# A change to a kernel

A Trainium2 kernel in Tile. Each change is traced through the code before it is run; then its result is given, and at the end why.

## The inputs

From the reference program:

~~~python
D_MODEL = 1024
BATCH = 1
SEQ = 512
DEPTH = 2
MLA_HEADS = 8
MLA_NOPE = 64
MLA_ROPE = 32
MLA_V = 64
Q_LORA = 384
KV_LORA = 256
MLA_WIDTH = MLA_HEADS * MLA_V
DIL_PAIRS = ((128, 1), (512, 4), (2048, 16))
DIL_GROUPS = 3
DIL_HEADS = 8
DIL_HD = 64
DIL_WIDTH = DIL_HEADS * DIL_HD
ROT_DIM = DIL_HD // 4
MIX_WIDTH = MLA_WIDTH + DIL_WIDTH
ROPE_THETA = 500000.0
Q_BLOCK = 128
EPS = 1e-6
IN_SPLITS = (Q_LORA, KV_LORA, MLA_ROPE, MLA_WIDTH, 3 * DIL_GROUPS * DIL_WIDTH, DIL_WIDTH)
IN_WIDTH = Q_LORA + KV_LORA + MLA_ROPE + MLA_WIDTH + 3 * DIL_GROUPS * DIL_WIDTH + DIL_WIDTH
GRID_W = 64
CTX_LEN = 256
N_Q_HEADS = 8
N_KV_HEADS = 2
HEAD_DIM = 64
Q_PER_KV = N_Q_HEADS // N_KV_HEADS
ATTN_WIDTH = N_Q_HEADS * HEAD_DIM
KV_WIDTH = N_KV_HEADS * HEAD_DIM
ROPE_THETA_2 = 10000.0
POOL_WINDOWS = (2, 4, 8, 16)
POOL_GROUP = 128
POOL_WIDTH = POOL_GROUP * len(POOL_WINDOWS)
SG_GROUPS = 4
SG_GROUP_WIDTH = 128
SG_CHUNK = 128
SG_WIDTH = SG_GROUPS * SG_GROUP_WIDTH
CONV_K = 3
def setup_inputs(seed=0):
    out = dict(first_inputs(seed))
    for name, value in second_inputs(seed + 1).items():
        if name != "x":
            out[name + "_2"] = value
    return out
def setup_inputs(seed=0):
    import zlib
    import numpy as np
    out = dict(_drawn_inputs(seed))
    spreads = {}
    factors = {'norm_g': 8.0,
     'q_norm_g': 8.0,
     'kv_norm_g': 8.0,
     'ctx_2': 5.451,
     'q_gain_2': 8.0,
     'k_gain_2': 8.0,
     'sg_gain_2': 4.651,
     'router_g_b_2': 20.897,
     'router_e_b_2': 22.484,
     'sg_b_2': 3.356}
    for name, (base, spread) in spreads.items():
        noise = np.random.default_rng([zlib.crc32(name.encode()), seed]).standard_normal(out[name].shape)
        drawn = base * np.exp(spread * noise) if base else spread * noise
        out[name] = __import__('jax').numpy.asarray(drawn.astype(out[name].dtype))
    for name, factor in factors.items():
        out[name] = (out[name] * factor).astype(out[name].dtype)
    return out
~~~

## The kernel

This version passes the check below. Parts that the changes do not touch are left out, as marked.

~~~python
import ml_dtypes
import numpy as np
import concourse.bass as bass
import concourse.tile as tile
from concourse import mybir
F32 = mybir.dt.float32
F32R = mybir.dt.float32r
BF16 = mybir.dt.bfloat16
I32 = mybir.dt.int32
U32 = mybir.dt.uint32
AF = mybir.ActivationFunctionType
ALU = mybir.AluOpType
AX = mybir.AxisListType
PSUM = bass.MemoryType.PSUM
DRAM = bass.MemoryType.DRAM
TAGS = {}
P = 128
S = 512
D = 1024
EPS = 1e-6
BIG = 1e30
DIL_SCALE = 64 ** -0.5
# ... lines 23 to 44 left out
    for L in range(2):
# ... lines 46 to 93 left out
        for L in range(2)
# ... lines 95 to 135 left out
    for L in range(2):
# ... lines 137 to 144 left out
def constants():
# ... lines 146 to 151 left out
    cd, sd = tables(S, 16, 500000.0)
    cl = np.arange(S).reshape(P, 4).T.reshape(-1)
# ... lines 154 to 158 left out
    cm, sm = tables(S, 32, 500000.0)
# ... lines 160 to 169 left out
    for r in range(4):
# ... lines 171 to 173 left out
        ok = (np.abs(key - (P * i + t)[:, None]) <= 64) & (key >= 0) & (key < S)
# ... lines 175 to 178 left out
    rows = S // 64
    half = 32
    inv2 = (np.float32(10000.0) ** (-np.arange(0, half, 2, dtype=np.float32) / np.float32(half))).astype(np.float32)
    row = np.repeat(np.arange(rows, dtype=np.float32), 64)
    colp = np.tile(np.arange(64, dtype=np.float32), rows)
    ang = np.stack([row[:, None] * inv2, colp[:, None] * inv2], axis=1)
# ... lines 185 to 187 left out
    tt = np.arange(S)
    ic = []
    for w in (2, 4, 8, 16):
        ic.append(1.0 / (np.clip(tt + w - w // 2, 0, S) - np.clip(tt - w // 2, 0, S)))
# ... lines 192 to 195 left out
    info = np.zeros((P, 4, 16, 3), np.float32)
    info[..., 0] = np.arange(P)[:, None, None]
    info[..., 1] = (P * np.arange(4) - 4096)[None, :, None]
    c["info"] = info.astype(bf)
    c["iota"] = np.tile(np.arange(P), (P, 1)).astype(bf)
    c["dil_mask"] = m.astype(bf)
    return c
LATE = ("v4", "sB", "gk", "ss8", "ss", *(f"rs_{c}{n}" for c in "vyhu" for n in "1n"))
# ... lines 204 to 228 left out
class K:
    def __init__(self, tc, ins, sb, ps, dr):
        self.tc, self.nc, self.I, self.sb, self.ps, self.dr = tc, tc.nc, ins, sb, ps, dr
# ... lines 232 to 235 left out
        self.of = {}
        self.mod = {}
        self.v4 = ("v4", 10)
        self.n = 0
        self.flip = 0
    def nm(self, s):
        self.n += 1
        return f"{s}_{self.n}"
    def t(self, shape, tag, bufs, dt=F32):
        pool = self.sb if tag in ("wraw", "whi", "wlo", "cath", "catl") else self.two if tag == "big" else self.of.get(tag, self.pool)
        if TAGS is not None:
            n = int(np.prod(shape[1:])) * (2 if dt == BF16 else 4)
            key = (pool.name, tag)
            TAGS[key] = max(TAGS.get(key, 0), n * bufs)
        return pool.tile(shape, dt, tag=tag, bufs=bufs, name=self.nm(tag))
    def phase(self, name, *groups):
        return Phase(self, name, groups)
    def const(self, key, shape, dt=F32, src=None):
        tl = self.sb.tile(shape, dt, tag="c_" + key, bufs=1, name="c_" + key)
        self.nc.sync.dma_start(tl, self.I[key] if src is None else src)
        return tl
    def arrive(self, halves=2):
        for _ in range(halves):
            if self.tail is not None:
# ... lines 260 to 270 left out
    def bank(self, tag, dt=F32):
        bufs = {"mm": 3, "s": 2, "pt": 2, "av": 1}[tag]
        return self.ps.tile([P, 512], dt, tag=tag, bufs=bufs, name=self.nm("ps" + tag))
# ... lines 274 to 277 left out
    def weights(self, src, off, n, gate=None, raw=None, sub=None, tag=None):
        nc = self.nc
        if raw is None:
            raw = self.raw(src, off, n)
        if gate is not None:
            m = gate.shape[-1]
            r3 = raw.rearrange("p (a b) -> p a b", b=m)
            nc.gpsimd.tensor_tensor(r3, r3, gate.unsqueeze(1).to_broadcast([P, n // m, m]), ALU.mult)
        hi = self.t([P, n], *(tag or ("whi", 3)), F32R)
        lo = self.t([P, n], *(tag or ("wlo", 3)), F32R)
        self.split_to(hi, lo, raw, sub)
        if self.extra is not None:
            next(self.extra, None)
        return hi, lo
    def mm3(self, out, lhs, rhs, first, last):
        mm = self.nc.tensor.matmul
        mm(out, lhs[0], rhs[0], start=first, stop=False)
        mm(out, lhs[0], rhs[1], start=False, stop=False)
        mm(out, lhs[1], rhs[0], start=False, stop=last)
    def fm(self, w, nk, rhs):
        acc = self.bank("mm")
        for c in range(nk):
            wc = (w[0][:, c * P : (c + 1) * P], w[1][:, c * P : (c + 1) * P])
            self.mm3(acc, wc, rhs[c], c == 0, c == nk - 1)
        return acc
    def copy(self, out, in_):
        self.flip ^= 1
        if self.flip:
            self.nc.scalar.activation(out, in_, AF.Copy)
        else:
            self.nc.vector.tensor_copy(out, in_)
    def rsqrt(self, ss, n, eps=True):
# ... lines 310 to 317 left out
        v.tensor_scalar(y.bitcast(I32), x.bitcast(I32), -0.5, float(0x5F3759DF), op0=ALU.mult, op1=ALU.add)
        v.tensor_scalar(h, x, -0.5, None, op0=ALU.mult)
        for _ in range(3):
# ... lines 321 to 327 left out
    def split_to(self, hi, lo, src, sub=None):
        self.nc.scalar.activation(hi, src, AF.Copy)
        (sub or self.nc.vector).tensor_tensor(lo, src, hi.bitcast(F32), ALU.subtract)
    def transpose_norm(self, xn, hT, i):
        nc = self.nc
        for q in range(2):
            pt = self.bank("pt")
# ... lines 335 to 339 left out
            ks = slice(4 * q, 4 * q + 4)
            self.split_to(hT[0][:, ks, c0 : c0 + P], hT[1][:, ks, c0 : c0 + P], src)
def run(g):
    for _ in g:
        pass
def weave(units, fill):
    total, done, j = sum(c for c, _ in fill), 0.0, 0
# ... lines 347 to 352 left out
def block1_layer(k, L, x, hT):
    nc, I, t, fm = k.nc, k.I, k.t, k.fm
    ident = k.ident
    if L:
        gB = t([P, D], "v4", 10)
# ... lines 358 to 362 left out
    def wc_weights(half):
        return [
            k.weights(I["wc"][L], half * 2688 + k0_ * 336, nk * 336, raw=raws[k0_ // 3] if half == 0 else None,
                      tag=("v4", 10) if half == 0 and k0_ < 6 else None)
            for k0_, nk in chunks
        ]
    def latents(half, i):
        acc = k.bank("mm")
        for c in range(8):
            w = wc[half][c // 3]
            o = (c % 3) * 336
            k.mm3(acc[:, 0:336], tok(c, slice(i * P, (i + 1) * P)),
                  (w[0][:, o : o + 336], w[1][:, o : o + 336]), c == 0, c == 7)
        k.copy(cts[i][:, half * 336 : (half + 1) * 336], acc[:, 0:336])
    wc = [wc_weights(0)] if L else []
    ctp = [t([P, 2, 672], "PT", 2) for _ in range(2)]
# ... lines 379 to 396 left out
    def qk(hp):
        out = qks[hp] = {}
        tiles = []
        R = []
        def block(b):
# ... lines 402 to 404 left out
            acc = fm(k.weights(I["wqk"][L], (hp * 6 + b) * 1024, 1024), 8, hfm)
            if (tt, g) == (1, 0):
# ... lines 407 to 410 left out
                nc.scalar.activation(body, acc, AF.Copy)
            else:
                dst = body = t([P, 512], "qk", 10)
                nc.scalar.activation(
                    dst.rearrange("p (r l) -> p r l", r=4),
                    acc.rearrange("p (l r) -> p r l", r=4),
                    AF.Copy,
                    scale=-DIL_SCALE if tt == 0 else 1.0,
# ... lines 419 to 424 left out
        def rope():
            dil_cs = t([P, 2, 512], "v4", 10)
            nc.sync.dma_start(dil_cs, I["dil_cs"])
            for j in range(2):
# ... lines 429 to 434 left out
                else:
                    for sl, perm in ((slice(0, 32), "p (r l) -> p r l"), (slice(32, 64), "p (r l) -> p l r")):
# ... lines 437 to 443 left out
    def vproj(half):
        vs = vss[half] = {}
        ws = {}
        def tile(g, i):
            if i == 0:
                base = (half * 3 + g) * 2048
                ws[g] = [k.weights(I["wv"][L], base + c * 1024, 1024) for c in range(2)]
                vs[g] = t([P, 4, 256], "v4", 10)
            acc = k.bank("mm")
            sl = slice(i, 512, 4) if g else slice(i * P, (i + 1) * P)
            for c in range(8):
                w, o = ws[g][c // 4], (c % 4) * 256
                k.mm3(acc[:, 0:256], tok(c, sl), (w[0][:, o : o + 256], w[1][:, o : o + 256]), c == 0, c == 7)
            if g:
                nc.scalar.activation(vs[g][:, i, :], acc[:, 0:256], AF.Copy, scale=0.5)
            else:
                for src, dst in ((0, 64), (64, 0)):
                    nc.scalar.activation(vs[g][dst : dst + 64, (i + (src > 0)) % 4, :], acc[src : src + 64, 0:256], AF.Copy, scale=0.5)
        return [(2.6, lambda g=g, i=i: tile(g, i)) for g in (1, 2, 0) for i in range(4)]
    def gate(which, hp):
        def step():
            acc = fm(k.weights(I["wg"][L], (which * 4 + hp) * 1024, 1024), 8, hfm)
            sg = gates[(which, hp)] = t([P, 512], "gc", 2)
            nc.scalar.activation(sg, acc, AF.Tanh, scale=0.5)
            nc.vector.scalar_tensor_tensor(sg, sg, 1.0, acc, op0=ALU.add, op1=ALU.mult)
        return [(5.1, step)]
    def wout(grp, ws=None):
        ws = ws or []
        def tile(i):
            if not ws:
                ws.extend(k.weights(I["wo"][L], grp * 2048 + n * 1024, 1024) for n in range(2))
            cat = cats[grp]
            for n in range(2):
                acc = k.bank("mm")
                for b in range(2):
                    cs = slice(i * P, (i + 1) * P)
                    w = ws[n]
                    k.mm3(acc, (cat[0][:, b, cs], cat[1][:, b, cs]),
                          (w[0][:, b * 512 : (b + 1) * 512], w[1][:, b * 512 : (b + 1) * 512]), b == 0, b == 1)
                xs = x[:, i, n * 512 : (n + 1) * 512]
                nc.vector.tensor_tensor(xs, acc, xs, ALU.add)
        return [(2.6, lambda i=i: tile(i)) for i in range(4)]
    def proj(hp):
        w = []
        def query():
            w.append(k.weights(I["wm"][L], 1792 + hp * 640, 640))
            qa = fm(w[0], 3, cT[0:3])
            for e in range(2):
                h = 2 * hp + e
                q = t([96, 512], "qk", 10)
                nc.scalar.activation(q[0:64, :], qa[e * 64 : e * 64 + 64, :], AF.Copy, scale=-MLA_SCALE)
# ... lines 495 to 505 left out
    def steps(fill):
        for _, s in fill:
# ... lines 508 to 514 left out
    for i in range(4):
        junk = t([P, 512], "pr", 3)
        nc.scalar.activation(junk[:, 0:384], cts[i][:, 0:384], AF.Square, scale=float(384 ** -0.5), accum_out=ss[:, i : i + 1])
        nc.scalar.activation(junk[:, 0:256], cts[i][:, 384:640], AF.Square, scale=float(256 ** -0.5), accum_out=ss[:, 4 + i : 5 + i])
# ... lines 519 to 528 left out
    def latent(b):
        pt = k.bank("pt")
        for i in range(4):
            nc.tensor.transpose(pt[:, i * P : (i + 1) * P], cts[i][:, b * P : (b + 1) * P], ident)
        c_ = t([P, 2, 512], "v4", 10, F32R)
        nc.scalar.activation(c_[:, 0, :], pt, AF.Copy, scale=gs[:, b : b + 1])
        nc.vector.scalar_tensor_tensor(c_[:, 1, :], pt, gs[:, b : b + 1], c_[:, 0, :].bitcast(F32), op0=ALU.mult, op1=ALU.subtract)
# ... lines 536 to 549 left out
    nc.vector.tensor_tensor(ko[:, :, 0:16], ko[:, :, 0:16], kt_, ALU.subtract)
# ... lines 551 to 553 left out
    pt = k.bank("pt")
# ... lines 555 to 559 left out
    w2 = k.weights(I["wm"][L], 768, 1024)
# ... lines 561 to 565 left out
    mcs = t([P, 2, 512], "v4", 10)
# ... lines 567 to 572 left out
    nc.vector.tensor_tensor(o1, o1, t1, ALU.subtract)
    nc.vector.tensor_tensor(o2, o2, t2, ALU.add)
    for half in range(2):
        v = t([P, 4, 256], "v4", 10)
        for i in range(4):
            acc = k.bank("mm")
            for c in range(2):
                o = half * 512 + c * 256
                ct = cT[3 + c]
                k.mm3(acc[:, 0:256], (ct[0][:, i * P : (i + 1) * P], ct[1][:, i * P : (i + 1) * P]),
                      (w2[0][:, o : o + 256], w2[1][:, o : o + 256]), c == 0, c == 1)
            nc.scalar.activation(v[:, i, :], acc[:, 0:256], AF.Copy, scale=0.5)
# ... lines 585 to 587 left out
    def softmax(pr, bias, src):
        l = t([P, 1], "l", 4)
        nc.scalar.activation(pr, src, AF.Exp, scale=-1.0, bias=bias, accum_out=l)
# ... lines 591 to 593 left out
    heads = [Head() for _ in range(16)]
    def scores(u):
# ... lines 596 to 599 left out
        rows = slice(e * 64, e * 64 + 64)
        if i == 0:
            hd.PT, hd.pr = t([P, 4, 512], "PT", 2), {}
        sp = k.bank("s")
        mn = t([P, 1], "mn", 4)
        cs = slice(i * P, (i + 1) * P)
# ... lines 606 to 611 left out
        else:
# ... lines 613 to 615 left out
            for j in range(4):
                nc.tensor.matmul(
                    sp[32 * j : 32 * j + 32, 0:256],
                    q0[rows, i * P + 32 * j : i * P + 32 * j + 32],
                    k0[rows, P * j : P * j + 256],
                    start=True, stop=True, tile_position=(e * 64, 32 * j),
                )
            nc.tensor.matmul(sp[:, 256:384], q1[rows, cs], k1[rows, cs], start=True, stop=True)
            nc.tensor.matmul(sp[:, 384:512], q2[rows, cs], k2[rows, cs], start=True, stop=True)
# ... lines 625 to 628 left out
    def transposed(u):
        h, i = u // 4, u % 4
        hd = heads[h]
        pt = k.bank("pt")
        for j in range(4):
            nc.tensor.transpose(pt[:, j * P : (j + 1) * P], hd.pr[i][:, j * P : (j + 1) * P], ident)
        if h < 8:
            dst = hd.PT[:, :, i * P : (i + 1) * P]
        else:
            dst = hd.PT[:, i, :].rearrange("p (j q) -> p j q", j=4)
        k.copy(dst, pt.rearrange("p (j q) -> p j q", j=4))
    def values(h):
        dil, hh = h // 8, h % 8
        e, hp = hh % 2, hh // 2
        rows = slice(e * 64, e * 64 + 64)
        if e == 0:
            k.av = k.bank("av")
        av, PT = k.av, heads[h].PT
        o = av[rows, :]
        hc = (hh % 4) * 64
        if not dil:
            for kt in range(4):
                nc.tensor.matmul(o, vm[hh // 4][:, kt, hc : hc + 64], PT[:, kt, :], start=kt == 0, stop=kt == 3)
        else:
            vs = vss[hh // 4]
            for g in (1, 2):
                for r in range(4):
                    nc.tensor.matmul(
                        o[:, r * P : (r + 1) * P],
                        vs[g][:, r, hc : hc + 64],
                        PT[:, r, (g + 1) * P : (g + 2) * P],
                        start=g == 1 and r == 0, stop=False,
                    )
            for i in range(4):
                for j in range(2):
                    nc.tensor.matmul(
                        o.rearrange("p (r l) -> p r l", r=4)[:, :, 32 * i : 32 * i + 32],
                        vs[0][:, (i + j) % 4, hc : hc + 64],
                        PT[:, :, j * P + 32 * i : j * P + 32 * i + 32],
                        start=False, stop=i == 3 and j == 1,
                    )
        if e == 1:
# ... lines 671 to 676 left out
            grp = 2 * dil + hp // 2
            if hp % 2 == 0:
                cats[grp] = (t([P, 2, 512], "cath", 1, F32R), t([P, 2, 512], "catl", 1, F32R))
            cat = cats[grp]
            k.split_to(cat[0][:, hp % 2, :], cat[1][:, hp % 2, :], sg)
    def unit(u):
        if u < 64:
            scores(u)
        if 2 <= u < 66:
            transposed(u - 2)
        if u >= 6 and (u - 3) % 4 == 3:
# ... lines 688 to 700 stand in the diff
    )
    steps(proj(0))
    steps(gate(0, 0))
    for w, fill in enumerate(fills):
        n = 8 if w < 7 else 11
        weave([lambda u=u: unit(u) for u in range(8 * w, 8 * w + n)], fill)
    if L:
        k.kvw = [k.weights(I["ew"], c * 1024, 1024) for c in range(2)]
    w3 = wout(3, [k.weights(I["wo"][L], 6144 + n * 1024, 1024, tag=("v4", 10) if n else None) for n in range(2)])
    def tail():
        for _, s in w3:
# ... lines 712 to 719 left out
def adaln(k, rows):
    nc, I, t = k.nc, k.I, k.t
    def cond(key):
        c = t([P, D], "sB" if key == "c" else "v4", 1 if key == "c" else 10)
        th = t([P, D], "v4", 10)
        nc.sync.dma_start(c, I[key].to_broadcast([P, D]))
        nc.scalar.activation(th, c, AF.Tanh, scale=0.5)
        nc.vector.scalar_tensor_tensor(c, th, 1.0, c, op0=ALU.add, op1=ALU.mult)
        return c
    for _ in range(8):
# ... lines 730 to 732 left out
    for L in range(2):
# ... lines 734 to 742 left out
        for j in (*range(16, 48), *range(16)):
# ... lines 744 to 747 left out
            if L == 0 and j < 16:
                junk = t([P, D], "v4", 10)
                nc.vector.tensor_tensor_reduce(junk, w, sC, 1.0, 0.0, ALU.mult, ALU.add, mcf[:, j : j + 1])
            nc.vector.tensor_tensor_reduce(w, w, sB, 1.0, 0.0, ALU.mult, ALU.add, mf[:, j : j + 1])
            yield
        nc.vector.scalar_tensor_tensor(mf, mf, 0.5, b, op0=ALU.mult, op1=ALU.add)
        if L == 0:
            nc.vector.scalar_tensor_tensor(mcf, mcf, 0.5, b[:, 0:16], op0=ALU.mult, op1=ALU.add)
            nc.vector.scalar_tensor_tensor(mc[:, 1, :], mc[:, 1, :], 1.0, g[:, 0, :], op0=ALU.add, op1=ALU.mult)
            crow = k.dr.tile([2, D], F32, name="crow")
            nc.gpsimd.dma_start(crow.rearrange("v (p j) -> p v j", p=P), mc)
            rows["ctx"] = crow
        for v, n in ((1, 0), (4, 1)):
            nc.vector.scalar_tensor_tensor(m[:, v, :], m[:, v, :], 1.0, g[:, n, :], op0=ALU.add, op1=ALU.mult)
# ... lines 762 to 767 stand in the diff
    return o
def rms(k, src, tag=None):
    xn = k.t([P, D], *(tag or k.v4))
    ss = k.t([P, 1], "ss", 2)
    k.nc.scalar.activation(xn, src, AF.Square, scale=float(D ** -0.5), accum_out=ss)
    return xn, k.rsqrt(ss, 1)
def modulated(k, src, A, sh, tag=None, add=None):
    xn, rs = rms(k, src, tag)
    k.nc.vector.scalar_tensor_tensor(xn, src, rs, A, op0=ALU.mult, op1=ALU.mult)
    (add or k.nc.vector).tensor_tensor(xn, xn, sh, ALU.add)
    return xn
def new_cat(k, last=False):
    if last:
        return (k.t([P, 2, 512], "cath", 1, F32R), k.t([P, 2, 512], "catl", 1, F32R))
    return (k.t([P, 2, 512], "cbth", 2, F32R), k.t([P, 2, 512], "cbtl", 2, F32R))
def wout2(k, src, grp, cat, x, g1B):
    ws = [k.weights(src, (grp * 2 + n) * 1024, 1024, gate=g1B[:, n * 512 : (n + 1) * 512]) for n in range(2)]
    def tiles():
        for i in range(4):
            for n in range(2):
                acc = k.bank("mm")
                for b in range(2):
                    cs = slice(i * P, (i + 1) * P)
                    w = ws[n]
                    k.mm3(acc, (cat[0][:, b, cs], cat[1][:, b, cs]),
                          (w[0][:, b * 512 : (b + 1) * 512], w[1][:, b * 512 : (b + 1) * 512]), b == 0, b == 1)
                xs = x[:, i, n * 512 : (n + 1) * 512]
                k.nc.vector.tensor_tensor(xs, acc, xs, ALU.add)
                yield
    return tiles()
def token_acc(k, ws, lhs, nk):
    acc = k.bank("mm")
    for c in range(nk):
        w = ws[c // 4]
        o = (c % 4) * 256
        k.mm3(acc[:, 0:256], lhs(c), (w[0][:, o : o + 256], w[1][:, o : o + 256]), c == 0, c == nk - 1)
    return acc
def tokmajor(k, ws, lhs, nk, dst):
    k.copy(dst, token_acc(k, ws, lhs, nk)[:, 0:256])
def hparts(hT):
    fmv = [(hT[0][:, c, :], hT[1][:, c, :]) for c in range(8)]
    def tok(i):
        sl = slice(i * P, (i + 1) * P)
        return lambda c: (hT[0][:, c, sl], hT[1][:, c, sl])
    return fmv, tok
def ctx_steps(k):
    nc, I, t = k.nc, k.I, k.t
    xs, aT, mods = {}, {}, []
    Tc = {}
    def norm(i):
        if i == 0:
            mods.extend((brow(k, k.rows["ctx"], 1), brow(k, k.rows["ctx"], 0)))
            Tc["gk"] = t([P, 64], "gk", 1)
            nc.sync.dma_start(Tc["gk"], I["qkg"][1:2, :].to_broadcast([P, 64]))
        xc = t([P, D], "v4", 10)
        nc.sync.dma_start(xc, I["ctx"][i * P : (i + 1) * P, :])
        xs[i] = modulated(k, xc, *mods)
    def transposed(i):
        aT[i] = [t([P, 8, P], "v4", 10, F32R) for _ in range(2)]
        k.transpose_norm(xs[i], aT[i], 0)
    def project(i):
        if i == 0:
            Tc["t"] = t([P, D], "v4", 10)[:, 0:512].rearrange("p (i n) -> p i n", i=2)
# ... lines 831 to 833 left out
        sq = t([P, D], "v4", 10)[:, 0:128]
        nc.scalar.activation(sq, T[:, i, 0:128], AF.Square, scale=0.125)
# ... lines 836 to 844 left out
    def keys():
        T = Tc["t"]
        pt = k.bank("pt")
        for i in range(2):
            nc.tensor.transpose(pt[:, i * P : (i + 1) * P], T[:, i, 0:128], k.ident)
        KcT = t([P, D], "v4", 10)[:, 0:256]
        nc.scalar.activation(KcT, pt[:, 0:256], AF.Copy)
# ... lines 852 to 854 left out
def twice(k, dst, src):
    for half in (slice(0, 64), slice(64, 128)):
        k.nc.scalar.activation(dst[0][half, :], src, AF.Copy)
        k.nc.vector.tensor_tensor(dst[1][half, :], src, dst[0][half, :].bitcast(F32), ALU.subtract)
def even_mixer(k, x, rows):
    nc, I, t = k.nc, k.I, k.t
    v, ident = nc.vector, k.ident
    hT = [t([P, 8, 512], "big", 2, F32R) for _ in range(2)]
    fgB = t([P, D], *k.v4)
    nc.sync.dma_start(fgB, I["final_g"].to_broadcast([P, D]))
    A, sh = brow(k, rows[0], 1), brow(k, rows[0], 0)
    def normed(i):
        xi, u, xn, ss = x[:, i, :], t([P, D], *k.v4), t([P, D], *k.v4), t([P, 2], "ss2", 2)
        nc.scalar.activation(xn, xi, AF.Square, scale=float(D ** -0.5), accum_out=ss[:, 0:1])
        v.tensor_tensor(u, xi, fgB, ALU.mult)
        nc.scalar.activation(xn, u, AF.Square, scale=float(D ** -0.5), accum_out=ss[:, 1:2])
# ... lines 871 to 876 left out
        nc.scalar.activation(xi, u, AF.Copy, scale=rs[:, 0:1])
# ... lines 878 to 888 left out
    g1B = t([P, D], *k.v4)
    nc.sync.dma_start(g1B, rows[0][2:3, :].to_broadcast([P, D]))
    T = [t([P, 640], "T", 4) for _ in range(4)]
    V = t([P, 4, P], "V", 1)
    ss = t([P, 40], "ss40", 1)
    def finish(h0, nh):
        hs = slice(h0 * 64, (h0 + nh) * 64)
        for i in range(4):
            sq = t([P, 768], "pr", 3)[:, 0 : nh * 64]
            nc.scalar.activation(sq, T[i][:, hs], AF.Square, scale=0.125)
# ... lines 899 to 905 left out
            r1, r2 = (t([P, 192], "r", 2)[:, 0 : nh * 32].rearrange("p (h a d) -> p h a d", h=nh, a=2) for _ in range(2))
# ... lines 907 to 910 left out
            v.tensor_tensor(x1, x1, r1, ALU.subtract)
# ... lines 912 to 916 left out
    def normal(i, xn):
        k.transpose_norm(xn, hT, i)
        acc = token_acc(k, k.kvw, tok(i), 8)
        k.copy(T[i][:, 0:128], acc[:, 0:128])
        k.copy(V[:, i, :], acc[:, 128:256])
# ... lines 922 to 928 left out
    def pool_means(b):
        acc = k.fm(k.weights(I["ew"], (6 + b) * 1024, 1024), 8, hfm)
        p = t([P, 640], *k.v4)
        nc.gpsimd.memset(p[:, 48:64], 0.0)
        nc.gpsimd.memset(p[:, 576:592], 0.0)
        nc.scalar.activation(p[:, 64:576], acc, AF.Copy)
        src, lag = p, [(-1, 0), (-1, 1), (-2, 2), (-4, 4)]
        margin = [0, 1, 3, 7]
        for lev in range(b + 1):
            dst = t([P, 640], *k.v4)
# ... lines 939 to 945 left out
        nc.gpsimd.tensor_tensor(p[:, 64:576], ic, p[:, 64:576], ALU.subtract)
        pooled[b] = p
    def pool_mix(b):
# ... lines 949 to 951 left out
        y = k.bank("mm")
        nc.tensor.matmul(y, pw[:, b * P : (b + 1) * P], pooled[b][:, 64:576], start=True, stop=True)
        hi, lo = cat[0][:, b % 2, :], cat[1][:, b % 2, :]
        nc.scalar.activation(hi, y, AF.Copy, scale=psc[:, b : b + 1])
        v.scalar_tensor_tensor(lo, y, psc[:, b : b + 1], hi.bitcast(F32), op0=ALU.mult, op1=ALU.subtract)
    def wout(grp):
        tiles = []
        def half(i):
            if i == 0:
                tiles.append(wout2(k, I["mo"][0], grp, cats[grp], x, g1B))
            next(tiles[0])
        return [(1.3, lambda i=i: half(i)) for i in range(8)]
    Qs, prs, PTs = {}, {}, {}
    def queries(hp):
        ptq = k.bank("pt")
        for i in range(4):
            nc.tensor.transpose(ptq[:, i * P : (i + 1) * P], T[i][:, (hp + 1) * P : (hp + 2) * P], ident)
        for e in range(2):
            rows_ = slice(e * 64, e * 64 + 64)
            Q = Qs[(hp, e)] = t([P, 512], "Q", 4, F32R)
            nc.scalar.activation(Q[0:64, :], ptq[rows_, :], AF.Copy, scale=-0.125)
            v.scalar_tensor_tensor(Q[64:128, :], ptq[rows_, :], -0.125, Q[0:64, :].bitcast(F32), op0=ALU.mult, op1=ALU.subtract)
    def scores(u):
        hp, i, e = u // 8, u % 8 // 2, u % 2
        g, cs = hp // 2, slice(i * P, (i + 1) * P)
        sx, sc = k.bank("s"), k.bank("mm")
# ... lines 978 to 987 left out
        nc.scalar.activation(pr[:, 0:512], sx, AF.Exp, scale=-1.0, bias=mn[:, 2:3], accum_out=l[:, 0:1])
        nc.scalar.activation(pr[:, 512:768], sc[:, 0:256], AF.Exp, scale=-1.0, bias=mn[:, 2:3], accum_out=l[:, 1:2])
# ... lines 990 to 992 left out
    def transposed(u):
        PT = PTs[u] = t([P, 6, P], "PT", 4)
        for nk, o in ((4, 0), (2, 4)):
            pt = k.bank("pt")
            for j in range(nk):
                nc.tensor.transpose(pt[:, j * P : (j + 1) * P], prs[u][:, (o + j) * P : (o + j + 1) * P], ident)
            k.copy(PT[:, o : o + nk, :], pt[:, 0 : nk * P].rearrange("p (j q) -> p j q", j=nk))
    def values(u):
        hp, i = u // 8, u % 8 // 2
        g, cs = hp // 2, slice(i * P, (i + 1) * P)
        if i == 0:
            k.av = k.bank("av")
# ... lines 1005 to 1008 left out
        if i == 3:
# ... lines 1010 to 1012 left out
            k.split_to(cat[0][:, hp % 2, :], cat[1][:, hp % 2, :], k.av)
# ... lines 1014 to 1025 left out
    Kc = [(t([P, 256], "Kc", 4, F32R), t([P, 256], "Kc", 4, F32R)) for _ in range(2)]
    ckv = t([P, 512], "ckv", 1)
    nc.sync.dma_start(ckv, k.ctx_kv)
    Kx = [(t([P, 512], "Kx", 4, F32R), t([P, 512], "Kx", 4, F32R)) for _ in range(2)]
    ptx = k.bank("pt")
# ... lines 1031 to 1035 left out
    queries(0)
    pool_means(1)
    means = lambda b: (5.1, lambda: pool_means(b))
    mix = lambda b: (0.9, lambda: pool_mix(b))
    q = lambda hp: (0.5, lambda: queries(hp))
    fills = (
        [q(1), means(2), means(3)],
        [q(2), mix(0), mix(1)] + wout(2),
        [q(3), mix(2), mix(3)] + wout(3),
        wout(0) + [(1.3, lambda: router(k, 0))],
    )
    for w, fill in enumerate(fills):
# ... lines 1048 to 1062 stand in the diff
    g1B = t([P, D], "v4", 7)
    nc.sync.dma_start(g1B, rows[1][2:3, :].to_broadcast([P, D]))
    sgg = t([P, 512], "gc", 2)
    nc.sync.dma_start(sgg, I["sgg"].to_broadcast([P, 512]))
    sgw = t([P, 4, P], "gc", 2)
    nc.sync.dma_start(sgw, I["sgw"])
    sgb = t([P, 4, P], "rope", 3)
    nc.sync.dma_start(sgb, I["sgb"].to_broadcast([P, 512]))
    cw = t([P, 4, 3], "cw", 1)
    nc.sync.dma_start(cw, I["cw"])
    v = t([P, 4, 512], "PT", 2)
# ... lines 1074 to 1078 left out
    for i in range(4):
        sq = t([P, 512], "pr", 3)
        nc.scalar.activation(sq, v[:, i, :], AF.Square, scale=float(P ** -0.5))
# ... lines 1082 to 1089 left out
    def conv(b, cat):
        hx = t([P, 512], "qk", 8)
        nc.scalar.activation(hx, block(0, b), AF.Copy)
# ... lines 1093 to 1101 left out
        k.split_to(cat[0][:, b % 2, :], cat[1][:, b % 2, :], zc)
    def spatial(g, cat):
        s = k.bank("s")
# ... lines 1105 to 1110 left out
        k.split_to(cat[0][:, g % 2, :], cat[1][:, g % 2, :], y)
    for part, grp0 in ((conv, 2), (spatial, 0)):
        for half in range(2):
            last = part is spatial and half == 1
            if last:
                router(k, 1)
            cat = new_cat(k, last)
# ... lines 1118 to 1120 left out
            if last:
                k.tail = tail
            else:
                run(tail)
def router(k, L):
    nc = k.nc
    rb = k.rb = k.two.tile([P, 20], F32, tag="rb", bufs=1, name=k.nm("rb"))
    rw = k.t([P, 160], "rws", 1)
    nc.sync.dma_start(rw, k.I["rw"][L][:, 160:320])
    nc.sync.dma_start(rb, k.I["rb"][L].to_broadcast([P, 20]))
    shift = k.bank("mm")[:, 0:20]
    for c in range(8):
# ... lines 1133 to 1139 stand in the diff
    k.v4 = ("v4", 3)
    ident = k.ident
    v = nc.vector
    small = lambda shape, nm, dt=F32: t(shape, nm, 1, dt)
    iota, tri, info = small([P, P], "iota", BF16), small([P, 2 * P + 19], "tri", BF16), small([P, 4, 16, 3], "info", BF16)
    A, sh = brow(k, rows[L], 4), brow(k, rows[L], 3)
    for tl, nm_ in ((iota, "iota"), (tri, "tri"), (info, "info")):
        nc.sync.dma_start(tl, I[nm_])
    rb = k.rb
# ... lines 1149 to 1155 stand in the diff
    ss, lg, rank = small([P, 4], "sm"), small([P, 4, 20], "lg"), small([P, 4, 20], "rank")
    G, Ab, pos = small([P, 4, 4], "G"), small([P, 4, 16], "Ab", BF16), small([P, 4, 16], "pos")
    rss, tTs, lgp = [], {}, {}
    def turned(i, src, dst):
        tT = tTs[i] = dst.rearrange("p (c t) -> p c t", c=8)
        for q in range(2):
            pt = k.bank("pt")
            for j in range(4):
                nc.tensor.transpose(pt[:, j * P : (j + 1) * P], src[:, (4 * q + j) * P : (4 * q + j + 1) * P], ident)
            nc.scalar.activation(tT[:, 4 * q : 4 * q + 4, :], pt.rearrange("p (k t) -> p k t", k=4), AF.Copy)
    def logits(i):
        lgp[i] = k.bank("s" if i == 3 else "mm")[:, 0:20]
        for c in range(8):
            nc.tensor.matmul(lgp[i], tTs[i][:, c, :], rw[:, c * 20 : (c + 1) * 20], start=c == 0, stop=c == 7)
    def head(i):
        nc.scalar.activation(xgs[i], x[:, i, :], AF.Square, scale=float(D ** -0.5), accum_out=ss[:, i : i + 1])
        v.tensor_tensor(ys[i], x[:, i, :], A, ALU.mult)
    def modulate(i, engine):
        if engine is v:
            v.scalar_tensor_tensor(ys[i], ys[i], rss[i], sh, op0=ALU.mult, op1=ALU.add)
        else:
            nc.scalar.activation(ys[i], ys[i], AF.Copy, scale=rss[i])
            engine.tensor_tensor(ys[i], ys[i], sh, ALU.add)
        nc.sync.dma_start(tscr[i * P : (i + 1) * P, :], ys[i])
    def route(i):
# ... lines 1181 to 1185 left out
        v.tensor_tensor(eq, other, mine, ALU.is_equal)
# ... lines 1187 to 1191 left out
        v.tensor_scalar(G[:, i, :], rank[:, i, 0:4], 0.0, None, op0=ALU.is_equal)
        Gb = G[:, i, :].unsqueeze(2).to_broadcast([P, 4, 4])
        v.scalar_tensor_tensor(Ab[:, i, :].rearrange("p (g e) -> p g e", e=4), r[:, 1:5, :], 2.0, Gb, op0=ALU.is_lt, op1=ALU.mult)
        o = rt[:, i * 16 : i * 16 + 16]
        for j in range(i):
            nc.tensor.matmul(o, tri[:, P : 2 * P], Ab[:, j, :], start=j == 0, stop=False)
        nc.tensor.matmul(o, tri[:, 0:P], Ab[:, i, :], start=i == 0, stop=True)
        v.tensor_scalar(pos[:, i, :], Ab[:, i, :], -8192.0, 8192.0, op0=ALU.mult, op1=ALU.add)
        v.tensor_tensor(pos[:, i, :], pos[:, i, :], o, ALU.add)
        v.scalar_tensor_tensor(info[:, i, :, 2:3].rearrange("p (g e) o -> p g (e o)", e=4), r[:, 1:5, :], 1.0, Gb, op0=ALU.is_equal, op1=ALU.mult)
# ... lines 1202 to 1204 left out
    def places(dst, e_pos, e_info):
        oh = t([P, 4, P], "oh", 2, BF16)
        nc.tensor.matmul(dst, tri[:, P : 2 * P], tri[:, 2 * P + 16 :], start=True, stop=False)
        for i in range(4):
            v.tensor_scalar(oh[:, i, :], iota, e_pos[:, i, :], None, op0=ALU.is_equal)
            nc.tensor.matmul(dst, oh[:, i, :], e_info[:, i, :], start=False, stop=i == 3)
    def indices(src, n, nm):
        gi, di = t([P, n], nm + "g", 5, U32), t([P, n], nm + "d", 5, U32)
        with nc.allow_low_precision(reason="sums of small whole numbers"):
# ... lines 1214 to 1216 left out
    idx = []
    def place(e0, n):
        pix = rt[:, 64:112].rearrange("p (e c) -> p e c", c=3)
        for e in range(e0, e0 + n):
            places(pix[:, e, :], pos[:, :, e : e + 1], info[:, :, e, :])
        gi, di = indices(pix[:, e0 : e0 + n, :], n, "ix")
        idx.extend((gi[:, j : j + 1], di[:, j : j + 1]) for j in range(n))
    fetched = []
    def fetch(gi):
        xg = xgs[len(fetched) % 4]
        fetched.append(xg)
        nc.gpsimd.indirect_dma_start(
            out=xg, out_offset=None, in_=tscr, in_offset=bass.IndirectOffsetOnAxis(ap=gi, axis=0),
            bounds_check=S - 1, oob_is_err=False,
# ... lines 1231 to 1233 left out
    def gate_up(e):
        raw = t([P, 4096], "big", 2) if e % 4 < 2 else t([P, 4096], "bigm", 2)
        for c2 in range(2):
            hs = slice(c2 * 2048, (c2 + 1) * 2048)
# ... lines 1238 to 1243 left out
    with tc.manual_schedule(engines={mybir.EngineType.PE, mybir.EngineType.Pool, mybir.EngineType.Activation}):
# ... lines 1245 to 1274 left out
        xg0 = fetch(idx[0][0])
        split0(2)
    def store(y, di):
        nc.gpsimd.indirect_dma_start(
            out=ybuf, out_offset=bass.IndirectOffsetOnAxis(ap=di, axis=0), in_=y, in_offset=None,
            bounds_check=2 * S - 1, oob_is_err=False,
        )
    def hidden(gu):
        th = t([P, 256], "pr", 2)
        nc.scalar.activation(th, gu[:, 0:256], AF.Tanh, scale=0.5)
# ... lines 1285 to 1287 left out
    g2B = brow(k, rows[L], 5)
    def up(e):
        xg = fetch(idx[e][0]) if e else xg0
        xT = (t([P, 8, P], "xTh", 2, F32R), t([P, 8, P], "xTl", 2, F32R))
        for q in range(2):
            pt = k.bank("pt")
            for j in range(4):
                nc.tensor.transpose(pt[:, j * P : (j + 1) * P], xg[:, (4 * q + j) * P : (4 * q + j + 1) * P], ident)
            ks = slice(4 * q, 4 * q + 4)
            k.split_to(xT[0][:, ks, :], xT[1][:, ks, :], pt.rearrange("p (k t) -> p k t", k=4))
        gu = k.bank("s")
        raw = gate_up(e) if e else raw0
        for c1 in range(4):
            w = pre[c1] if e == 0 and c1 < 3 else k.weights(None, 0, 1024, raw=raw[:, c1 * 1024 : (c1 + 1) * 1024])
            for cc in range(2):
                c = c1 * 2 + cc
                k.mm3(gu, (xT[0][:, c, :], xT[1][:, c, :]),
                      (w[0][:, cc * 512 : (cc + 1) * 512], w[1][:, cc * 512 : (cc + 1) * 512]), c == 0, c == 7)
        hm = hidden(gu)
        return hm
    def down(e, hm):
        pt = k.bank("pt")
        for j in range(2):
            nc.tensor.transpose(pt[:, j * P : (j + 1) * P], hm[:, j * P : (j + 1) * P], ident)
        hs = t([P, 256], "hs", 2)
        nc.scalar.activation(hs, pt[:, 0:256], AF.Copy)
        y = t([P, D], "y", 4)
        ws = t([P, 1024], "wraw", 4), t([P, 1024], "wraw", 4)
        for n, w in enumerate(ws):
            nc.sync.dma_start(w, wsrc(e)[:, 4096 + n * 1024 : 4096 + (n + 1) * 1024])
        for n, w in enumerate(ws):
            acc = k.bank("mm")
            for c in range(2):
# ... lines 1321 to 1327 stand in the diff
    r5 = rank.rearrange("p i (g e) -> p i g e", e=4)[:, :, 1:5, :]
    Gb = G.unsqueeze(3).to_broadcast([P, 4, 4, 4])
    gm, ge, gs = small([P, 4], "gm"), small([P, 4, 4], "ge"), small([P, 4], "gsum")
    v.tensor_reduce(gm, lg[:, :, 0:4], AX.X, ALU.max)
    v.tensor_tensor(ge, lg[:, :, 0:4], gm.unsqueeze(2).to_broadcast([P, 4, 4]), ALU.subtract)
    nc.scalar.activation(ge, ge, AF.Exp)
    v.tensor_reduce(gs, ge, AX.X, ALU.add)
    E1, E2 = small([P, 4, 16], "E1"), small([P, 4, 16], "E2")
    E1v, E2v = (E.rearrange("p i (g e) -> p i g e", e=4) for E in (E1, E2))
    v.tensor_scalar(E1v, r5, 0.0, None, op0=ALU.is_equal)
    v.tensor_scalar(E2v, r5, 1.0, None, op0=ALU.is_equal)
    v.tensor_tensor(E2, E2, E1, ALU.subtract)
    v.tensor_tensor(E2v, E2v, Gb, ALU.mult)
    v.tensor_tensor(E2v, E2v, L5[:, :, 1:5, :], ALU.mult)
    wt = k.two.tile([P, 2, 4], F32, name=k.nm("wt"))
    e2 = small([P, 4], "e2")
    v.tensor_reduce(e2, E2, AX.X, ALU.add)
    nc.scalar.activation(e2, e2, AF.Exp)
    v.scalar_tensor_tensor(gs, e2, 1.0, gs, op0=ALU.add, op1=ALU.mult)
    v.reciprocal(gs, gs)
    v.tensor_scalar(wt[:, 0, :], gs, 0.5, None, op0=ALU.mult)
    v.tensor_tensor(wt[:, 1, :], wt[:, 0, :], e2, ALU.mult)
    total = k.bank("mm")
    for j in range(4):
        nc.tensor.matmul(total[:, 0:16], tri[:, P : 2 * P], Ab[:, j, :], start=j == 0, stop=j == 3)
    most = small([P, 1], "most")
# ... lines 1354 to 1369 stand in the diff
            for part in range(1, 4):
                ps_ = t([P, 4, 1], "vpos", 1)
                v.tensor_scalar(ps_, pos[:, :, bass.ds(ev, 1)], -float(P * part), None, op0=ALU.add)
                px = k.bank("av")
                places(px[:, 0:3], ps_, inf)
                gi, di = indices(px[:, 0:3].rearrange("p (e c) -> p e c", c=3), 1, "iv")
                xg = fetch(gi)
                xT = t([P, 8, P], "xTh", 2)
                for q in range(2):
                    pt = k.bank("pt")
                    for j in range(4):
                        nc.tensor.transpose(pt[:, j * P : (j + 1) * P], xg[:, (4 * q + j) * P : (4 * q + j + 1) * P], ident)
                    k.copy(xT[:, 4 * q : 4 * q + 4, :], pt.rearrange("p (k t) -> p k t", k=4))
                gu = k.bank("s")
# ... lines 1384 to 1389 left out
                hm = hidden(gu)
                pt = k.bank("pt")
                for j in range(2):
                    nc.tensor.transpose(pt[:, j * P : (j + 1) * P], hm[:, j * P : (j + 1) * P], ident)
                hs = t([P, 256], "pr", 2)
                k.copy(hs, pt[:, 0:256])
                y = t([P, D], "y", 4)
                for n in range(2):
                    raw = t([P, 1024], "wraw", 4)
                    o0 = 4096 + n * 1024
                    nc.sync.dma_start(raw, I["me"][bass.ds(ev + L * 16, 1), :, o0 : o0 + 1024].rearrange("o p n -> p (o n)"))
                    acc = k.bank("mm")
                    for c in range(2):
                        nc.tensor.matmul(acc, hs[:, c * P : (c + 1) * P], raw[:, c * 512 : (c + 1) * 512], start=c == 0, stop=c == 1)
# ... lines 1404 to 1420 stand in the diff
        tc.tile_pool(name="sb", bufs=1) as sb,
        tc.tile_pool(name="ps", bufs=1, space=PSUM) as ps,
        tc.tile_pool(name="dr", bufs=1, space=DRAM) as dr,
    ):
        k = K(tc, I, sb, ps, dr)
        x = sb.tile([P, 4, D], F32, name="x")
        def dump():
# ... lines 1428 to 1433 stand in the diff
            nc.sync.dma_start(k.dil_mask, I["dil_mask"])
            k.mla_cs_tm = k.pool.tile([P, 2, 4, 16], F32, name="mla_cs_tm")
            nc.sync.dma_start(k.mla_cs_tm, I["mla_cs_tm"])
        with k.phase("two"):
            k.two = k.pool
            with tc.manual_schedule(engines={mybir.EngineType.PE, mybir.EngineType.SP}):
                first = Phase(k, "one", (), True)
                late = Phase(k, "late", (LATE,), False, "right")
                first.__enter__()
                late.__enter__()
                hT = [k.t([P, 8, 512], "big", 2, F32R) for _ in range(2)]
                k.rows = rows
                k.extra = adaln(k, rows)
                k.late = tables
                k.gB = k.t([P, D], "v4", 10)
# ... lines 1449 to 1454 left out
                def turn():
                    if not opened:
                        first.close()
                        opened.append(Phase(k, "early", (EARLY,), False).__enter__())
                        k.v4 = ("e4", 7)
                    else:
                        late.close()
                        opened.append(Phase(k, "even", (), True, "right").__enter__())
                k.turn = turn
                for L in range(2):
                    block1_layer(k, L, x, hT)
                    k.late = None
                k.extra = None
                even_mixer(k, x, rows)
                for ph in reversed(opened):
                    ph.close()
# ... lines 1471 to 1481 stand in the diff
                moe(k, 1, x, rows, out)
def kernel(**inputs):
    import concourse.bacc as bacc
    from concourse.bass_utils import run_bass_kernel_spmd
    arrays = {f"in_{n}_dram": np.ascontiguousarray(a) for n, a in {**layout(inputs), **constants()}.items()}
    nc = bacc.Bacc("TRN2", target_bir_lowering=False, num_devices=1)
    ins = {
        n[3:-5]: nc.dram_tensor(n, a.shape, mybir.dt.from_np(a.dtype), kind="ExternalInput").ap()
        for n, a in arrays.items()
    }
    out = nc.dram_tensor("out_0_dram", (S, D), F32, kind="ExternalOutput").ap()
# ... lines 1493 to 1495 left out
    return r.results[0]["out_0_dram"].reshape(1, S, D)
~~~

## The check

Each version is built for the chip and then run in the instruction-level simulator with its race detector on. The run must end, and the outputs must be finite and agree with the reference within bounds. A version can fail by a data race, a semaphore race, a deadlock, NaN or inf, wrong values, a read of memory that it has not written, or a refusal by the build. The simulator fills memory that was never written with NaN and refuses most reads of bytes that still belong to an earlier tile. Tile gives a tile its slot at its first write; tiles of one tag take their slots in the order in which the code first writes them, while other ready work may be reordered; a deadlock over slots is found when the kernel is built.

## Change 1, to the kernel above

~~~diff
--- before.py
+++ after.py
@@ -688,13 +688,14 @@
             values((u - 3) // 4)
     qk_ = [qk(hp) for hp in range(4)]
     ctx = [] if L == 0 else ctx_steps(k)
+    zero = (0.1, lambda: clear(k, k.ybuf[L], t([P, D], "v4", 10), nc.scalar))
     w2 = wout(2)
     fills = (
         proj(1) + v0[6:10] + gate(0, 1),
         proj(2) + v0[10:12] + gate(0, 2),
         proj(3) + qk_[0][0:2] + gate(0, 3) + wout(0),
         qk_[0][2:6] + v1[0:4] + gate(1, 0),
-        qk_[1] + gate(1, 1) + wout(1),
+        [zero] + qk_[1] + gate(1, 1) + wout(1),
         qk_[2] + v1[4:12],
         qk_[3] + ctx[0:2] + gate(1, 2) + w2[0:2],
         gate(1, 3) + ctx[2:4] + w2[2:4],
@@ -762,6 +763,10 @@
         r = k.dr.tile([6, D], F32, name=f"mrow_{L}")
         nc.gpsimd.dma_start(r.rearrange("v (p j) -> p v j", p=P), m)
         rows[L] = r
+def clear(k, ybuf, z, queue):
+    k.nc.gpsimd.memset(z, 0.0)
+    for j in range(8):
+        queue.dma_start(ybuf[j * P : (j + 1) * P, :], z)
 def brow(k, rows, v):
     o = k.t([P, D], *k.v4)
     k.nc.sync.dma_start(o, rows[v : v + 1, :].to_broadcast([P, D]))
@@ -1048,15 +1053,12 @@
         n = 8 if w < 3 else 12
         weave([lambda u=u: unit(u) for u in range(8 * w, 8 * w + n)], fill)
     k.tail = wout2(k, I["mo"][0], 1, cats[1], x, g1B)
-def odd_mixer(k, x, rows, combine):
+def odd_mixer(k, x, rows):
     nc, I, t = k.nc, k.I, k.t
     hT = [t([P, 8, 512], "big", 2, F32R) for _ in range(2)]
     k.v4 = ("v4", 7)
     A, sh = brow(k, rows[1], 1), brow(k, rows[1], 0)
-    y0 = [t([P, 2, D], "PT", 2) for _ in range(2)]
-    y1 = [t([P, D], nm, 2) for nm in ("cbth", "cbtl", "cbth", "cbtl")]
     def normed(i):
-        combine(i, lambda c, i: y1[i] if c else y0[i // 2][:, i % 2, :])
         return modulated(k, x[:, i, :], A, sh)
     k.norms(normed, lambda i, xn: k.transpose_norm(xn, hT, i))
     hfm, tok = hparts(hT)
@@ -1133,7 +1135,7 @@
         nc.tensor.matmul(shift, k.mod[L][:, 3, c : c + 1].to_broadcast([P, P]), rw[:, c * 20 : (c + 1) * 20], start=c == 0, stop=c == 7)
     nc.vector.tensor_tensor(rb, rb, shift, ALU.add)
 SMALL = ("iota", "tri", "info", "rw", "lg", "sm", "cmp", "rank", "G", "E1", "E2", "gm", "ge", "gsum", "e2",
-         "Ab", "pos", "most", "over", "oh", "ixg", "ixd", "vinf", "vpos", "ivg", "ivd",
+         "Ab", "pos", "most", "over", "oh", "row", "spread", "w15", "w2", "ixg", "ixd", "vinf", "vpos", "ivg", "ivd",
          "rs_v2", "rs_y2", "rs_h2", "rs_u2")
 def moe(k, L, x, rows, out):
     nc, I, t, tc = k.nc, k.I, k.t, k.tc
@@ -1149,7 +1151,7 @@
     rw = small([P, 160], "rw")
     nc.sync.dma_start(rw, I["rw"][L][:, 0:160])
     tscr = k.dr.tile([S, D], F32, name=f"tscr{L}")
-    ybuf = k.dr.tile([2 * S, D], F32, name=f"ybuf{L}")
+    ybuf = k.ybuf[L]
     xgs = [t([P, D], "xg", 4) for _ in range(4)]
     ys = [t([P, D], "y", 4) for _ in range(4)]
     rt = k.bank("av")
@@ -1321,7 +1323,9 @@
                 nc.tensor.matmul(acc, hs[:, c * P : (c + 1) * P], w[:, c * 512 : (c + 1) * 512], start=c == 0, stop=c == 1)
             ns = slice(n * 512, (n + 1) * 512)
             v.tensor_tensor(y[:, ns], acc, g2B[:, ns], ALU.mult)
-        store(y, idx[e][1])
+        if e < 15:
+            store(y, idx[e][1])
+        return y
     hm = up(0)
     place(1, 3)
     L5 = lg.rearrange("p i (g e) -> p i g e", e=4)
@@ -1354,16 +1358,50 @@
     v.tensor_reduce(most, total[:, 0:16], AX.X, ALU.max)
     over = small([P, 1], "over", I32)
     v.tensor_scalar(over, most, -float(P), 0.0, op0=ALU.add, op1=ALU.max)
-    for e in range(16):
+    reg = nc.values_load(over[0:1, 0:1], min_val=0, max_val=S)
+    for e in range(15):
         if e < 3:
             place(4 * e + 4, 4)
-        nxt = up(e + 1) if e < 15 else None
-        down(e, hm)
-        hm = nxt
+        if e == 3:
+            row = small([P, 1], "row")
+            v.tensor_copy(row, idx[15][0])
+            spread = t([P, 4, P], "spread", 1, F32R)
+            for i in range(4):
+                v.tensor_scalar(spread[:, i, :], iota, row, -float(P * i), op0=ALU.subtract, op1=ALU.is_equal)
+            w15, w2 = small([P, 4], "w15"), small([P, 4], "w2")
+            sec = info[:, :, 15, 2]
+            v.tensor_tensor(w15, Ab[:, :, 15], sec, ALU.subtract)
+            v.tensor_tensor(w15, w15, wt[:, 0, :], ALU.mult)
+            v.tensor_tensor(w2, sec, wt[:, 1, :], ALU.mult)
+            v.tensor_tensor(w15, w15, w2, ALU.add)
+        if e < 14:
+            nxt = up(e + 1)
+            down(e, hm)
+            hm = nxt
+    down(14, hm)
+    hm = up(15)
     if out is None:
         k.ahead = [k.weights(I["ow"], c * 1024, 1024) for c in range(2)]
-    reg = nc.values_load(over[0:1, 0:1], min_val=0, max_val=S)
+    def combine(i, c, y, split):
+        nc.sync.dma_start(y, ybuf[c * S + i * P : c * S + (i + 1) * P, :])
+        xi, w = x[:, i, :], wt[:, c, i : i + 1]
+        if split:
+            nc.scalar.activation(y, y, AF.Copy, scale=w)
+            nc.gpsimd.tensor_tensor(xi, xi, y, ALU.add)
+        else:
+            v.scalar_tensor_tensor(xi, y, w, xi, op0=ALU.mult, op1=ALU.add)
+    yt = [t([P, 4, D], "big", 2) for _ in range(2)]
+    for i in range(4):
+        for c in range(2):
+            combine(i, c, yt[c][:, i, :], c == 1)
+    y = down(15, hm)
+    yhl = t([P, 4, D], "bigm", 2, F32R)
+    yh, yl = yhl[:, 0, :], yhl[:, 1, :]
+    for n in range(2):
+        ns = slice(n * 512, (n + 1) * 512)
+        k.split_to(yh[:, ns], yl[:, ns], y[:, ns])
     with tc.If(reg > 0):
+        clear(k, ybuf, t([P, D], "y", 4), nc.sync)
         with tc.For_i(0, 16, 1) as ev:
             inf = t([P, 4, 3], "vinf", 1, BF16)
             v.tensor_copy(inf, info[:, :, bass.ds(ev, 1), :].rearrange("p i o c -> p i (o c)"))
@@ -1404,17 +1442,20 @@
                     ns = slice(n * 512, (n + 1) * 512)
                     v.tensor_tensor(y[:, ns], acc, g2B[:, ns], ALU.mult)
                 store(y, di)
-    def combine(i, tile):
-        for c in range(2):
-            y = tile(c, i)
-            nc.sync.dma_start(y, ybuf[c * S + i * P : c * S + (i + 1) * P, :])
-            v.scalar_tensor_tensor(x[:, i, :], y, wt[:, c, i : i + 1], x[:, i, :], op0=ALU.mult, op1=ALU.add)
-    if out is None:
-        return combine
-    yt = [t([P, 4, D], "bigm", 2) for _ in range(2)]
+        for i in range(4):
+            for c in range(2):
+                combine(i, c, t([P, D], "y", 4), False)
+    def last(i):
+        for n in range(2):
+            ns = slice(n * 512, (n + 1) * 512)
+            acc = k.bank("mm")
+            nc.tensor.matmul(acc, spread[:, i, :], yh[:, ns], start=True, stop=False)
+            nc.tensor.matmul(acc, spread[:, i, :], yl[:, ns], start=False, stop=True)
+            v.scalar_tensor_tensor(x[:, i, ns], acc, w15[:, i : i + 1], x[:, i, ns], op0=ALU.mult, op1=ALU.add)
     for i in range(4):
-        combine(i, lambda c, i: yt[c][:, i, :])
-        nc.sync.dma_start(out[i * P : (i + 1) * P, :], x[:, i, :])
+        last(i)
+        if out is not None:
+            (nc.scalar if i % 2 else nc.sync).dma_start(out[i * P : (i + 1) * P, :], x[:, i, :])
 def body(tc, I, out, stop=None):
     nc = tc.nc
     with (
@@ -1428,6 +1469,7 @@
             for i in range(4):
                 nc.sync.dma_start(out[i * P : (i + 1) * P, :], x[:, i, :])
         k.ctx_kv = dr.tile([P, 512], F32, name="ctx_kv")
+        k.ybuf = [dr.tile([2 * S, D], F32, name=f"ybuf{L}") for L in range(2)]
         rows = {}
         def tables():
             k.dil_mask = k.pool.tile([P, 4, 512], BF16, name="dil_mask")
@@ -1471,11 +1513,11 @@
             if stop == "h0m":
                 return dump()
             with k.phase("moe0", SMALL, ("v4",), ("xg",), ("y",), ("bigm",)):
-                combine = moe(k, 0, x, rows, None)
+                moe(k, 0, x, rows, None)
             if stop == "h1":
                 return dump()
             with k.phase("odd", ("PT", "gc", "rope", "pr", "qk", "k0"), ("v4",)):
-                odd_mixer(k, x, rows, combine)
+                odd_mixer(k, x, rows)
             if stop == "h1m":
                 return dump()
             with k.phase("moe1", SMALL, ("v4",), ("xg",), ("y",), ("bigm",)):
~~~

### Trace

1. Inventory, in diff order.
- block1_layer: a `zero` unit goes at the head of fill 4. It takes one `v4` tile, calls `clear` on `k.ybuf[L]` and issues from the ACT queue.
- `clear`: one Pool memset of z [128,1024] and eight DMAs into rows j*128 to j*128+127.
- odd_mixer: loses the `combine` argument and the y0 (`PT`) and y1 (`cbth`/`cbtl`) tiles.
- SMALL: gains row, spread, w15, w2.
- moe: `ybuf` now comes from `k.ybuf[L]`; `down` stores only for e < 15 and returns y; `values_load` moves ahead of the loop; the loop runs 15 trips.
- moe, after the loop: down(14), up(15), combine into `big` tiles, down(15), and a split into a `bigm` tile.
- If body: clears ybuf first and combines at its end. `last` adds expert 15 by matmul.
- body: allocates two DRAM tiles and changes the two calls.

2. Do the two ybufs get separate storage from a pool with bufs=1? The names are `ybuf0` and `ybuf1`. The passing kernel allocates `mrow_0` and `mrow_1` from one variable `r` in the same pool and keeps both in `rows` while later code reads them. So `ybuf0` and `ybuf1` likewise get distinct storage. `k.ybuf` is set before the phases and hence before `block1_layer`.

3. Does clear cover ybuf? j=0 writes rows 0..127, j=3 rows 384..511, j=7 rows 896..1023; 2*S = 1024. z is [128,1024] and each target is [128,1024]. Layer L clears ybuf[L], and both layers of block1 precede moe 0. Clear, scatter and load all go through one DRAM tile that Tile tracks, so the Pool scatters wait for the ACT-queue DMAs by semaphore. That matters, since the Trainium skill's DMA page says DMAs are not ordered by queue alone.

4. Can the extra `v4` tile jam the ten slots in window 4 (u = 32..39)? `values` for h=7 comes at u=34, so the second `v` of the MLA part is live at the start. Also live are vss[0] (3 tiles), the g=1 tile of vss[1] made in window 3, one `dil_cs`, and in layer 0, only at the end of the window, the `sC` row plus the adaln temporaries. That is about seven plus temporaries. The z tile needs only its memset and eight DMAs to be released and waits for no later `v4` tile. Its DMAs are on ACT, outside the manual PE and SP order. The adaln lines that fix the exact count are left out; no cycle shows in the printed ones.

5. The 15-trip loop by hand. hm = up(0). e=0: place(4..7), up(1), down(0). e=3: the new block, up(4), down(3). e=13: up(14), down(13). e=14: nothing. Then down(14) and up(15), later down(15). Every expert goes up and down once. idx[15] exists at e=3, because e=2 ran place(12,4). The `ixg` tag has five buffers and five place calls if the unseen first call is place(0,1), as place(1,3) and its successors imply. So idx[15] is still intact.

6. Is spread right? `(iota - row) == -P*i` holds where row = 128*i + t. For i=0 the immediate is -0.0, which equals 0.0 numerically. For i=3, row=400 gives t=16. Slot p is the partition, so lhsT [slot, token] gives out[token] = sum of y over slots. An empty slot's index must exceed S-1, since fetch relies on `bounds_check=S - 1`; info's column of -4096 points to a base of 4096 (the lines forming gi are left out). iota minus 4096 matches none of 0..-384.

7. Could an empty slot carry NaN, since 0 times NaN is NaN? An out-of-range fetch leaves xg as it was. All four `xgs` are written in `head` by Square activations, and later fetches put finite rows there. y of an empty slot is then finite and its product zero.

8. Weights of expert 15. Ab is 0/1 for a chosen expert, and info column 2 is 1 for the second choice. w15 = (Ab - sec)*wt0 + sec*wt1: a first choice gives wt0, a second gives wt1, an unchosen token 0. `wt` is written before the loop, and Ab and info by route, also before it. The shapes are [P,4] throughout, and all these operands are in SBUF.

9. Does every contribution count exactly once? The main combine reads ybuf with experts 0..14 and zeros elsewhere, including the first 128 slots of expert 15. `last` adds those. If an expert exceeds 128, the If clears ybuf, the loop stores parts 1..3 for ev = 0..15, and combine adds only them. An overflow token of expert 15 has w15 nonzero but no slot in spread, so `last` adds zero and the loop's store supplies it. Nothing is doubled.

10. Slots at the end of moe. `big`: raws 12 and 13 (12%4 and 13%4 below 2), then yt0 and yt1; those raws are finished in up(12) and up(13). `bigm`: raws 14 and 15, then yhl takes raw 14's slot after up(14). `y`: y[15] is read by split_to before the If, and clear's tile inside reuses an older slot. `k.ahead` holds two `whi`/`wlo` of three; down(15) uses `wraw` only, and the ahead raws are freed by their split. The yt loads wait for store(14), which depends on none of these later tiles. No cycle.

11. Operand legality. matmul takes F32R spread with F32R yh and yl, N=512, one bank, start then stop. `last` reads one PSUM tensor on VectorE, within the PSUM page's limit of one. The Pool add takes x and y in SBUF, and the ACT scale is a [P,1] slice of wt. `row` is float from U32, exact at this size. `split_to` covers both 512-column halves of yh and yl.

12. The moved `values_load`: `over` is written two lines above and never rewritten, so reg keeps its meaning to the If. x is updated by Pool, VectorE and `last`, all tracked on one tile. odd_mixer then reads finished x. The removed PT and cbth tiles took no waits with them that others need.

13. Space: spread adds 2 KiB and the rest a few bytes; the moe total cannot be formed from the printed lines.

14. Weighing: no certain fault found. Residual risks are a `v4` slot jam in window 4 and moe space. The riskiest new access is the load of ybuf rows that expert 15 never scatters; `queue.dma_start(ybuf[j * P : (j + 1) * P, :], z)` closes it. The forecast is a pass.

Verdict before the run: it passes the check (chance of passing: 77 in 100).

### Result

The version passed the check.

## Why change 1 passed

A near version deadlocked:

~~~text
DeadlockException: Deadlock detected!
Tile xTh_2840_13647 (needed by I-13602, BassTileConditionalBlock from kernel.py::1402) is waiting for a slot of tag 'xTh' of pool 'moe05' (bufs=2); only 1 of that tag's slots is held (by xTh_2831_13596), but this control-flow block can't start until as many are free as its body uses.
If the tiles on a line above must be live at the same time, raise bufs= for their tag or give some of them another tag.
  line 1534, in kernel: with tile.TileContext(nc) as tc:
~~~

From that version to this one:

~~~diff
--- before.py
+++ after.py
@@ -1396,5 +1396,6 @@
             combine(i, c, yt[c][:, i, :], c == 1)
     y = down(15, hm)
-    yh, yl = t([P, D], "xTh", 2, F32R), t([P, D], "xTl", 2, F32R)
+    yhl = t([P, 4, D], "bigm", 2, F32R)
+    yh, yl = yhl[:, 0, :], yhl[:, 1, :]
     for n in range(2):
         ns = slice(n * 512, (n + 1) * 512)
~~~

The easiest place to break was where expert 15's split result lives while `with tc.If(reg > 0):` runs. `yh` and `yl` are written before the block and read after it, by the two matmuls in `last`, so their slot stays held across the whole block.

The message gives the rule for `xTh` here: this control-flow block can't start until as many slots of that tag are free as its body uses. The body takes `xT = t([P, 8, P], "xTh", 2)` in each of three unrolled parts, and the tag has two slots.

The near version put `yh` in `"xTh"`. Its message says one slot was held, by xTh_2831_13596, and that I-13602, the conditional block, needed xTh_2840_13647. The numbers fit `yh` as the holder: by the printed lines the nine names given after it go to `yl`, the `y` passed to `clear`, `inf`, `ps_`, `px`, `oh`, `gi`, `di` and the body's first `xT`, which is then number 2840. The holder could be released only after `last`, which follows the block, so neither could go first.

Here `yhl = t([P, 4, D], "bigm", 2, F32R)` holds both halves, and no printed line of the body takes `"bigm"`. Some body lines are left out; the completed build shows they cause no such cycle. The body's `"y"` tiles are safe likewise: `k.split_to(yh[:, ns], yl[:, ns], y[:, ns])` is the last read of y[15] and comes before the block. The pass settles nothing about the chip.

The trace in hindsight. Step 10 was nearest: it put yhl in raw 14's `bigm` slot and freed y[15] before the If. But its "No cycle" never applied the block's slot rule to tiles held across it, so the real risk closed only in part.

False: step 10, "down(15) uses `wraw` only"; `down` also takes `hs` and `y`. Step 12, "`over` is written two lines above"; its `tensor_scalar` is one line above `reg`, the allocation two.

Steps 4 (adaln and other omitted `v4` users), 5 (an assumed place(0,1)), 6 (forming gi) and 13 (space) rested on left-out lines. The result settles the `v4` jam and moe space for this build.

To carry over. When a tile is written before a Tile conditional block and read after it, check that the block's body does not need more of that tag's slots than remain free, since the block waits until as many are free as its body uses.
